# A change to a kernel

A Trainium2 kernel in raw Bass. Each change is traced through the code before it is run; then its result is given, and at the end why.

## The inputs

From the reference program:

~~~python
D_MODEL = 1024
BATCH = 1
SEQ = 512
DEPTH = 1
D_MIX = 2 * D_MODEL
SSD_INNER = D_MIX // 2
SSD_HEAD_DIM = 64
SSD_HEADS = SSD_INNER // SSD_HEAD_DIM
SSD_GROUPS = 2
SSD_HEADS_PER_GROUP = SSD_HEADS // SSD_GROUPS
SSD_STATE = 128
CONV_WIDTH = 4
CONV_DIM = SSD_INNER + 2 * SSD_GROUPS * SSD_STATE
CHUNK = 128
POOL_WINDOWS = (2, 4, 8, 16)
POOL_WIDTH = D_MIX - SSD_INNER
POOL_GROUP_DIM = POOL_WIDTH // len(POOL_WINDOWS)
IN_PROJ_DIM = SSD_INNER + CONV_DIM + SSD_HEADS + POOL_WIDTH
MEM_LEN = 256
XATTN_HEADS = 4
XATTN_HEAD_DIM = D_MODEL // XATTN_HEADS
D_FF = int(math.ceil((8 * D_MODEL / 3) / 256) * 256)
EPS = 1e-6
DEPTH_2 = 2
CHUNK_2 = 64
Q_BLOCK = 128
N_MIXERS = 2
HEAD_DIM = 128
N_MEM = 256
MEM_HEADS = 4
MEM_WIDTH = MEM_HEADS * HEAD_DIM
MIX_WIDTH = 2 * D_MODEL
CONV_WIDTH_2 = MIX_WIDTH - MEM_WIDTH
CONV_KERNEL = 31
ATT_HEADS = (MIX_WIDTH - MEM_WIDTH) // HEAD_DIM
ATT_WIDTH = ATT_HEADS * HEAD_DIM
IDX_HEADS = 8
IDX_DIM = 64
TOPK_MAX = 256
NEG = -1e30
def setup_inputs(seed=0):
    out = dict(first_inputs(seed))
    for name, value in second_inputs(seed + 1).items():
        if name != "x":
            out[name + "_2"] = value
    return out
def setup_inputs(seed=0):
    import zlib
    import numpy as np
    out = dict(_drawn_inputs(seed))
    spreads = {}
    factors = {'conv_b': 2.897,
     'd_skip': 5.67,
     'ssd_norm': 4.102,
     'pool_scale': 4.26,
     'xattn_norm': 8.0,
     'mem_norm': 8.0,
     'ffn_norm': 3.824,
     'mem_2': 3.003,
     'mem_ln_g_2': 8.0,
     'mem_ln_b_2': 8.0,
     'a_conv_b_2': 8.0,
     'a_ln_g_2': 5.576,
     'a_ln_b_2': 8.0,
     'a_w_mkv_2': 3.614,
     'a_post_b_2': 4.059,
     'b_w_mkv_2': 4.921,
     'b_post_b_2': 5.681}
    for name, (base, spread) in spreads.items():
        noise = np.random.default_rng([zlib.crc32(name.encode()), seed]).standard_normal(out[name].shape)
        drawn = base * np.exp(spread * noise) if base else spread * noise
        out[name] = __import__('jax').numpy.asarray(drawn.astype(out[name].dtype))
    for name, factor in factors.items():
        out[name] = (out[name] * factor).astype(out[name].dtype)
    return out
~~~

## The kernel

This version passes the check below. Parts that the changes do not touch are left out, as marked.

~~~python
from contextlib import ExitStack
import numpy as np
import concourse.bass as bass
from concourse import mybir
ALU = mybir.AluOpType
ACT = mybir.ActivationFunctionType
AX = mybir.AxisListType
F32 = mybir.dt.float32
F32R = mybir.dt.float32r
P = 128
D = 1024
DT = D // P
T = 512
TT = T // P
MEM = 256
MT = MEM // P
KT = 8
WC = 256
# ... lines 19 to 31 left out
PAD = 15
# ... lines 33 to 36 left out
CT_ = CW // P
TAPS = 31
MH_ = 4
# ... lines 40 to 48 left out
    at, n = {}, 0
    for name, size in sizes:
        at[name] = n
        n += size
    return at, n
# ... lines 54 to 60 stand in the diff
def mem_step_tasks(layer, n):
    return ([(f"mv{layer}_{n // 2 - 1}", 1)] if n >= 2 and n % 2 == 0 else []) + \
           ([(f"ms{layer}_{n // 2}", 2)] if n < 8 and n % 2 == 0 else []) + \
# ... lines 64 to 68 left out
TASKS, N_TASKS = plan(
    [("params", 2), ("mem1", 4), ("x", DT), ("stat1", 1), ("xbcT", XS + GROUPS), ("acs", 1), ("cb", 2), ("abc0", 4)]
# ... lines 71 to 79 stand in the diff
    + [("mean_b", 1), ("var_b", 1), ("out", 8)])
CONV_FROM, CONV_TO = TASKS["ms0_0"], TASKS["a_mean"]
BANK, BEFORE, CONV_BEFORE = [], [], []
# ... lines 83 to 103 left out
COL = {}
# ... lines 105 to 110 left out
def program(nc, A, out):
    with ExitStack() as ctx:
        def sem(name):
            return ctx.enter_context(nc.semaphore(name))
        top = [nc.sbuf_base + 31 & ~31]
        ctx.enter_context(nc.sbuf_tensor("sbuf_map", [P, (nc.sbuf_usable_end - top[0]) // 4 - 16], F32))
        end = nc.sbuf_usable_end
        def at(name, shape, offset, dt=F32):
            return nc.alloc_sbuf_tensor_at(name, shape, dt, offset=offset)
        def region(nbytes):
            o = top[0]
            top[0] = o + (nbytes + 31) // 32 * 32
            assert top[0] <= end, top
            return o
        KB = 1024
        hT = at("hT", [P, DT, T], region(16 * KB))
# ... lines 127 to 133 stand in the diff
        y_lo = at("y_lo", [P, 12, T], rY + 24 * KB, F32R)
        rM = region(16 * KB)
        m_hi = at("m_hi", [P, DT, MEM], rM, F32R)
        m_lo = at("m_lo", [P, DT, MEM], rM + 8 * KB, F32R)
        rK = region(16 * KB)
# ... lines 139 to 144 stand in the diff
        ones = at("ones", [P, P], region(512))
        tri = at("tri", [P, P], region(512))
        cols = at("cols", [P, N_COLS], region(4 * N_COLS))
        eps = at("eps", [P, 2], region(8))
# ... lines 149 to 151 left out
        rstd = at("rstd", [P, T], rN)
        mean = at("mean", [P, T], rN + 2 * KB)
        nring = at("nring", [P, 2, T], rN + 4 * KB)
# ... lines 155 to 157 left out
        mstat = at("mstat", [P, 64], rSm)
        ROW = PAD + T + 1
# ... lines 160 to 184 left out
        qT = at("qT", [P, DT, T], rS)
        pT = at("pT", [P, MT, XH_, T], rS + 16 * KB)
# ... lines 187 to 195 stand in the diff
        cacc = at("cacc", [P, 2, T], rY + 26112 + 16 * KB)
        assert CT_ * (HP + T) * 4 <= 26112
        gates = at("gates", [P, 16, T], rS)
# ... lines 199 to 224 left out
        g_bank = ctx.enter_context(nc.psum_tensor("g_bank", [P, 4, T], F32))
        t_bank = ctx.enter_context(nc.psum_tensor("t_bank", [P, 4, T], F32))
        in_small, in_x, in_mem1, in_mem2 = sem("in_small"), sem("in_x"), sem("in_mem1"), sem("in_mem2")
# ... lines 228 to 231 left out
        w_used = sem("w_used")
        g_free = [sem("g_free0"), sem("g_free1")]
        t_ready = sem("t_ready")
        t_free = [sem(f"t_free{i}") for i in range(4)]
# ... lines 236 to 240 left out
        sq_ready, sq_used = sem("sq_ready"), sem("sq_used")
        std_ready = sem("std_ready")
        nt_ready, nhi_ready, nlo_ready = sem("nt_ready"), sem("nhi_ready"), sem("nlo_ready")
# ... lines 244 to 251 left out
        mvar_root, m2_t = sem("mvar_root"), sem("m2_t")
# ... lines 253 to 259 left out
        h_done = sem("h_done")
        q_ready, mx_ready, e_ready, p_ready, pT_ready = sem("q_ready"), sem("mx_ready"), sem("e_ready"), sem("p_ready"), sem("pT_ready")
# ... lines 262 to 268 stand in the diff
        qm_ready, gate_ready = sem("qm_ready"), sem("gate_ready")
        mm_max, mm_exp, mm_prob, mm_pT, mm_o = sem("mm_max"), sem("mm_exp"), sem("mm_prob"), sem("mm_pT"), sem("mm_o")
# ... lines 271 to 277 left out
        col = {n: (lambda c: (lambda k: cols[:, c + k:c + k + 1]))(c) for n, c in COL.items()}
        def w_cols(name, c0, k0=0):
            w = A[name][0]
            return lambda c: w[k0 * P:(k0 + KT) * P, bass.ds(c0 + c, WC)].rearrange("(k p) c -> p k c", p=P)
        block = ctx.enter_context(nc.Block())
        @block.sync
        def _(sp):
# ... lines 285 to 290 left out
            def stream(base, n, src, step=WC):
                def one(j, par, c, wait=True):
                    if wait:
                        slot_free(j)
                    load(j, par, src(c))
                if base < 2 or n < 4:
                    for i in range(n):
                        one(base + i, (base + i) % 2, i * step, base + i >= 2)
                    return
                with sp.Fori(0, n // 2) as t:
                    for i in range(2):
                        one(t * 2 + (base + i), (base + i) % 2, t * (2 * step) + i * step)
                for i in range(n // 2 * 2, n):
                    one(base + i, (base + i) % 2, i * step)
# ... lines 305 to 318 left out
            sp.dma_start(x_nat[:], A["x"][0].rearrange("(m p) d -> p m d", p=P)).then_inc(in_x, 16)
            for i, n in enumerate(("dt_bias", "a_log", "d_skip")):
                sp.dma_start(bc[:, i, :], A[n][0].partition_broadcast(P)).then_inc(in_bc, 16)
# ... lines 322 to 327 left out
            stream(JOBS["v"], 4, w_cols("w_in", V0))
            stream(JOBS["z"], 4, w_cols("w_in", Z0))
            j = JOBS["pool"]
# ... lines 331 to 343 stand in the diff
                base = JOBS[f"gu{c}"]
                with sp.Fori(0, n // 2) as t:
                    for i in range(2):
                        par = (base + i) % 2
                        slot_free(t * 2 + (base + i))
                        for h in range(2):
                            src = gu[:, :, bass.ds(t * (2 * P) + (h * D_FF + (f0 + i) * P), P)]
                            sp.dma_start(w_raw[:, par, :, h * P:(h + 1) * P], src).then_inc(w_loaded[par], 16)
# ... lines 352 to 399 left out
            def link(ins):
                pool_n[0] += 1
                ins.then_inc(pool_chain, 1)
                pool.wait_ge(pool_chain, pool_n[0])
# ... lines 404 to 443 left out
        def _(pe):
# ... lines 445 to 448 left out
            def products_T(par, hi, lo, kt=KT, n=T, k0=0, x0=0, pair=None):
                pair = par if pair is None else pair
                for f in range(2):
                    for k in range(kt):
                        ws = slice(f * P, (f + 1) * P)
                        for q, (ww, xx) in enumerate(((w_hi, hi), (w_hi, lo), (w_lo, hi))):
                            xk = xx(x0 + k) if callable(xx) else xx[:, x0 + k, 0:n]
                            last = nc.tensor.matmul(g_bank[:, 2 * pair + f, 0:n], ww[:, par, k0 + k, ws], xk,
                                                    start=(k == 0 and q == 0), stop=(k == kt - 1 and q == 2))
                return last
            def products_as_ready(j, hi, lo, wait, kt=KT, k0=0):
                par = j % 2
                slot(j, par, j // 2)
                for k in range(kt):
                    wait(k)
                    for f in range(2):
                        ws = slice(f * P, (f + 1) * P)
                        for q, (ww, xx) in enumerate(((w_hi, hi), (w_hi, lo), (w_lo, hi))):
                            last = nc.tensor.matmul(g_bank[:, 2 * par + f, :], ww[:, par, k, ws], xx[:, k0 + k, :],
                                                    start=(k == 0 and q == 0), stop=(k == kt - 1 and q == 2))
                last.then_inc(w_used, 1)
            def products_nat(par, hi, lo, mt, n=WC):
                for m in range(mt):
                    for k in range(KT):
                        for q, (xx, ww) in enumerate(((hi, w_hi), (hi, w_lo), (lo, w_hi))):
                            last = nc.tensor.matmul(g_bank[:, 2 * par + m // 2, m % 2 * WC:m % 2 * WC + n],
                                                    xx[:, k, m * P:(m + 1) * P], ww[:, par, k, 0:n],
                                                    start=(k == 0 and q == 0), stop=(k == KT - 1 and q == 2))
                return last
            def jobs(base, n, work):
                def one(j, par, free):
                    slot(j, par, free)
                    work(par).then_inc(w_used, 1)
                if base < 2 or n < 4:
                    for i in range(n):
                        j = base + i
                        one(j, j % 2, j // 2 if j >= 2 else None)
                    return
                with pe.Fori(0, n // 2) as t:
                    for i in range(2):
                        one(t * 2 + (base + i), (base + i) % 2, t + (base + i) // 2)
                for i in range(n // 2 * 2, n):
                    one(base + i, (base + i) % 2, (base + i) // 2)
            def bank(i):
                if BEFORE[i]:
                    pe.wait_ge(t_free[BANK[i]], BEFORE[i])
                return t_bank[:, BANK[i], :]
            def statistic(i, n, src, base, used):
                b = bank(i)
                for k in range(n):
                    pe.wait_ge(base[0], base[1] + k + 1)
                    last = nc.tensor.matmul(b, ones[:], src(k), start=(k == 0), stop=(k == n - 1))
                    if used is not None and k < n - 1:
                        last.then_inc(used, 1)
# ... lines 503 to 508 stand in the diff
            for s in range(4):
                n = SET_ROWS[s]
                last = nc.tensor.transpose(b[:, s * P:s * P + n], p_rows[0:n, s, :], ident[0:n, 0:n])
            last.then_inc(t_ready, 1)
            b = bank(1)
            n = SET_ROWS[4]
            nc.tensor.transpose(b[:, 0:n], p_rows[0:n, 4, :], ident[0:n, 0:n]).then_inc(t_ready, 1)
            pe.wait_ge(mem1_n, MT)
# ... lines 517 to 587 left out
            for c in range(CHUNKS):
# ... lines 589 to 601 left out
                for g in range(GROUPS):
# ... lines 603 to 606 left out
                    last.then_inc(t_ready, 1)
# ... lines 608 to 612 left out
                for g in range(2):
                    b = bank(TASKS[f"yT{c}"] + g)
                    for q in range(4):
                        k = 4 * g + q
# ... lines 617 to 626 stand in the diff
                pe.wait_ge(p_ready, m + 1)
                for mm in range(MT):
                    b = bank(TASKS[f"pT1_{m}"] + mm)
                    for h in range(XH_):
                        last = nc.tensor.transpose(b[:, h * P:(h + 1) * P], pr[:, m % 2, h, mm * P:(mm + 1) * P], ident[:])
                    last.then_inc(t_ready, 1)
            for m in range(TT):
                for q in range(2):
                    b = bank(TASKS[f"s1_{m}"] + q)
                    for i in range(2):
                        h = 2 * q + i
                        for kk in range(2):
                            last = nc.tensor.matmul(b[:, i * MEM:(i + 1) * MEM], qT[:, 2 * h + kk, m * P:(m + 1) * P],
                                                    k1[:, 2 * h + kk, :], start=(kk == 0), stop=(kk == 1))
# ... lines 641 to 646 stand in the diff
                b = bank(TASKS["pv1"] + i)
                for mm in range(MT):
# ... lines 649 to 677 stand in the diff
            jobs(JOBS["a_qm"], 2, lambda par: products_T(par, x_hi, x_lo))
            def mem_step(layer, n):
                kT, vn = k_m[layer], v_m[layer]
                if n >= 2 and n % 2 == 0:
# ... lines 682 to 688 left out
                    last.then_inc(t_ready, 1)
                if n < 8 and n % 2 == 0:
                    m = n // 2
                    pe.wait_ge(qm_ready, 2 * layer + 2)
                    for q in range(2):
# ... lines 694 to 698 left out
                        last.then_inc(t_ready, 1)
                if n % 2:
                    m = n // 2
                    pe.wait_ge(mm_prob, 4 * layer + m + 1)
                    for mm in range(MT):
                        b = bank(TASKS[f"mp{layer}_{m}"] + mm)
# ... lines 705 to 710 stand in the diff
            mem_step(0, 8)
            statistic(TASKS["a_mean"], CT_, lambda k: hc[:, k, HP:HP + T], (conv_done, 0), None)
            statistic(TASKS["a_var"], CT_, sq, (csq_ready, 0), csq_used)
            products_as_ready(JOBS["a_out"], x_hi, x_lo, lambda k: pe.wait_ge(yf_lo, 4 + k + 1))
            jobs(JOBS["a_out"] + 1, 4 - 1, lambda par: products_T(par, x_hi, x_lo))
            products_as_ready(JOBS["a_out"] + 4, ya_hi, ya_lo, lambda k: pe.wait_ge(yf_lo, min(12 + k + 1, 16)))
# ... lines 717 to 721 left out
            products_as_ready(JOBS["b_qi"], x_hi, x_lo, lambda k: pe.wait_ge(nlo_ready, 4 * DT + k + 1))
# ... lines 723 to 780 left out
        def _(act):
            def copy(o, i, scale=1.0):
                return nc.scalar.activation(o, i, ACT.Copy, scale=scale)
            def ready(i):
                act.wait_ge(t_ready, i + 1)
                return t_bank[:, BANK[i], :]
# ... lines 787 to 789 left out
            def link(ins):
                act_n[0] += 1
                ins.then_inc(act_chain, 1)
                act.wait_ge(act_chain, act_n[0])
            def squares(n, used0, ready_wait):
                for k in range(n):
                    ready_wait(k)
                    if k >= 2:
                        act.wait_ge(sq_used, used0 + k - 1)
                    nc.scalar.activation(nring[:, k % 2, :], hT[:, k, :], ACT.Square).then_inc(sq_ready, 1)
# ... lines 800 to 837 left out
            def norm_hi(base, k):
                act.wait_ge(nt_ready, base + k + 1)
                copy(x_hi[:, k, :], nring[:, k % 2, :]).then_inc(nhi_ready, 1)
# ... lines 841 to 936 left out
            for g in range(4):
                act.wait_ge(pool_group, g + 1)
                for f in range(2):
                    copy(y_hi[:, 2 * g + f, :], g_bank[:, 2 * ((j + 1 + g) % 2) + f, :], col["pool_scale"](2 * g + f)).then_inc(yp_hi, 1)
            for c in range(CHUNKS):
                act.wait_ge(y_ready, c + 1)
                link(nc.scalar.activation(xdd[:], y_nat[:], ACT.Square, accum_out=ysum[:, c, 0:1]))
                nc.scalar.activation(ysum[:, c, 1:2], ysum[:, c, 0:1], ACT.Sqrt, bias=eps[:, 0:1], scale=1.0 / SSD_INNER).then_inc(ysq_ready, 1)
# ... lines 945 to 947 left out
                copy(y_nat[:], y_nat[:], ysum[:, c, 0:1]).then_inc(yn_ready, 1)
                for g in range(2):
                    b = ready(TASKS[f"yT{c}"] + g)
# ... lines 951 to 967 stand in the diff
                    b = ready(i)
# ... lines 969 to 974 stand in the diff
                    act.wait_ge(t_ready, TASKS[f"pT1_{m - 2}"] + 2)
                for q in range(2):
                    i = TASKS[f"s1_{m}"] + q
                    b = ready(i)
                    for s in range(2):
                        h = 2 * q + s
                        last = nc.scalar.activation(pr[:, m % 2, h, :], b[:, s * MEM:(s + 1) * MEM], ACT.Exp,
                                                    bias=sst[:, m, 1, h:h + 1], scale=1.0 / 16, accum_out=sst[:, m, 2, h:h + 1])
                    link(last)
                    act.nop().then_inc(t_free[BANK[i]], 1)
# ... lines 985 to 1036 stand in the diff
                    act.wait_ge(w_used, t * 2 + (JOBS["a_glu"] + i + 1))
                    nc.scalar.activation(nring[:, i, :], g_bank[:, 2 * par + 1, :], ACT.Sigmoid).then_inc(glu_s, 1)
            def qm_evac(layer, i, base):
                j = base + i
                act.wait_ge(w_used, j + 1)
                link(copy(qmT[:, 2 * i:2 * i + 2, :], g_bank[:, 2 * (j % 2):2 * (j % 2) + 2, :]))
                act.nop().then_inc(g_free[j % 2], 1)
                act.nop().then_inc(qm_ready, 1)
            def gate_evac(j, tile):
                act.wait_ge(w_used, j + 1)
                link(nc.scalar.activation(gates[:, tile:tile + 2, :], g_bank[:, 2 * (j % 2):2 * (j % 2) + 2, :], ACT.Silu))
                act.nop().then_inc(g_free[j % 2], 1)
                act.nop().then_inc(gate_ready, 1)
            def mem_step(layer, n):
# ... lines 1051 to 1057 left out
                if n < 8 and n % 2 == 0:
# ... lines 1059 to 1062 left out
                    for q in range(2):
                        i = TASKS[f"ms{layer}_{m}"] + q
                        b = ready(i)
                        for s in range(2):
                            h = 2 * q + s
                            last = nc.scalar.activation(prm[:, h, :], b[:, s * MEM:(s + 1) * MEM], ACT.Exp,
                                                        bias=mst[:, 4 * layer + m, 1, h:h + 1], scale=float(P) ** -0.5,
# ... lines 1070 to 1119 left out
            for k in range(CT_):
                act.wait_ge(cn_ready, k + 1)
                nc.scalar.activation(hc[:, k, HP:HP + T], hc[:, k, HP:HP + T], ACT.Silu, bias=col["a_ln_b"](k),
                                     scale=col["a_ln_g"](k)).then_inc(cs_ready, 1)
                if k:
                    y_part(k - 1)
            y_part(CT_ - 1)
            def layer_norm(name, layer, last_norm):
                mean_of(f"mean_{name}", D)
# ... lines 1129 to 1135 stand in the diff
                        nc.scalar.activation(x_hi[:, k, :], hT[:, k, :], ACT.Identity, bias=col["a_post_b"](k)).then_inc(nhi_ready, 1)
            layer_norm("a", 0, False)
            for n in range(2):
                j = JOBS["b_qi"] + n
                act.wait_ge(w_used, j + 1)
                link(copy(qiT[:, 2 * n:2 * n + 2, :], g_bank[:, 2 * (j % 2):2 * (j % 2) + 2, :]))
                act.nop().then_inc(g_free[j % 2], 1)
            j = JOBS["b_k"]
            act.wait_ge(w_used, j + 1)
# ... lines 1145 to 1218 left out
        def _(dve):
            v = nc.vector
            chain = [0]
            def link(ins, behind=0):
                ins.then_inc(dve_chain, 1)
                chain[0] = chain[0] + 1
                dve.wait_ge(dve_chain, chain[0] - behind)
            def done(ins, *signals):
                link(ins)
                for s in signals:
                    dve.nop().then_inc(s, 1)
            def ready(i):
                dve.wait_ge(t_ready, i + 1)
                return t_bank[:, BANK[i], :]
            def loop(n, per):
                start = chain[0]
                class Loop:
                    def __enter__(self):
                        self.f = dve.Fori(0, n)
                        t = self.f.__enter__()
                        chain[0] = t * per + start
                        return t
                    def __exit__(self, *e):
                        self.f.__exit__(*e)
                        chain[0] = start + n * per
                return Loop()
            def add_to_residual(base, n=4):
                for i in range(n):
                    j = base + i
                    dve.wait_ge(w_used, j + 1)
                    for f in range(2):
                        k = 2 * i + f
                        ins = v.tensor_tensor(hT[:, k, :], hT[:, k, :], g_bank[:, 2 * (j % 2) + f, :], ALU.add)
                        if f == 0:
                            ins.then_inc(h_done, 1)
                        else:
                            done(ins, h_done, g_free[j % 2])
            def rms_apply(nth, gain):
                base = nth * DT
                dve.wait_ge(std_ready, nth + 1)
                link(v.reciprocal(rstd[:], rstd[:]))
                for k in range(DT):
                    if k >= 2:
                        dve.wait_ge(nlo_ready, base + k - 1)
                    v.scalar_tensor_tensor(nring[:, k % 2, :], hT[:, k, :], gain(k), rstd[:], ALU.mult, ALU.mult).then_inc(nt_ready, 1)
                    if k:
                        rms_lo(base, k - 1)
                rms_lo(base, DT - 1)
# ... lines 1267 to 1393 left out
            for c in range(CHUNKS):
# ... lines 1395 to 1446 left out
                for g in range(2):
                    r = TASKS[f"yT{c}"] + g
                    b = ready(r)
                    for q in range(4):
                        k = 4 * g + q
                        dve.wait_ge(ys_hi, 8 * c + 4 * g + 4)
                        ins = v.scalar_tensor_tensor(x_lo[:, k, c * P:(c + 1) * P], b[:, q * P:(q + 1) * P], col["ssd_norm"](k),
                                                     x_hi[:, k, c * P:(c + 1) * P].bitcast(F32), ALU.mult, ALU.subtract)
                        if q < 3:
# ... lines 1456 to 1463 stand in the diff
                    ins = v.reduce_max(sst[:, m, 0, 2 * q:2 * q + 2], b, AX.X)
                link(ins)
# ... lines 1466 to 1475 left out
            for i in range(8):
                r = TASKS["pv1"] + i
# ... lines 1478 to 1514 stand in the diff
                f0 += n
                add_to_residual(JOBS[f"down{c}"])
            def final_lo(k):
                dve.wait_ge(nhi_ready, 3 * DT + k + 1)
                v.tensor_tensor(x_lo[:, k, :], hT[:, k, :], x_hi[:, k, :].bitcast(F32), ALU.subtract).then_inc(nlo_ready, 1)
            dve.wait_ge(std_ready, 4)
            link(v.reciprocal(rstd[:], rstd[:]))
            for k in range(DT):
                v.scalar_tensor_tensor(hT[:, k, :], hT[:, k, :], col["final_norm"](k), rstd[:], ALU.mult, ALU.mult).then_inc(nt_ready, 1)
# ... lines 1524 to 1597 left out
            def y_rest(k):
                dve.wait_ge(yf_hi, (k + 4) % 16 + 1)
                if k < 8:
                    src, hi, lo = gates[:, k, :], x_hi[:, k, :], x_lo[:, k, :]
# ... lines 1602 to 1743 left out
~~~

## The check

Each version is built for the chip and then run in the instruction-level simulator with its race detector on. The run must end, and the outputs must be finite and agree with the reference within bounds. A version can fail by a data race, a semaphore race, a deadlock, NaN or inf, wrong values, a read of memory that it has not written, or a refusal by the build. The simulator fills memory that was never written with NaN and refuses most reads of bytes that still belong to an earlier tile.

## Change 1, to the kernel above

~~~diff
--- before.py
+++ after.py
@@ -54,7 +54,7 @@
 FF_CHUNKS = [8, 8, 6]
 JOBS, N_JOBS = plan(
     [("kv1_k", 4), ("kv1_v", 4), ("xbc", 6), ("dt", 1), ("v", 4), ("z", 4), ("pool", 1), ("wo_pool", 4),
-     ("wo_ssd", 4), ("q1", 4), ("wo1", 4), ("kva_k", 2), ("kva_v", 2)]
+     ("wo_ssd", 4), ("q1", 4), ("kva_k", 2), ("kva_v", 2), ("wo1", 4)]
     + [x for c, n in enumerate(FF_CHUNKS) for x in ((f"gu{c}", n), (f"down{c}", 4))]
     + [("kvb_k", 2), ("kvb_v", 2), ("a_glu", CT_), ("a_qm", 2), ("a_gate", 8), ("a_out", 8),
        ("b_qi", 2), ("b_k", 1), ("b_v", 1), ("b_q", 6), ("b_qm", 2), ("b_gate", 8), ("b_out", 8)])
@@ -71,9 +71,9 @@
     + [t for c in range(CHUNKS) for t in
        ([(f"state{c}", 2)] * (c < CHUNKS - 1) + [(f"yoff{c}", 2)] * (c > 0) + [(f"ydiag{c}", 2)]
         + [(f"abc{c + 1}", 4)] * (c < CHUNKS - 1) + [(f"yT{c}", 2)])]
-    + [("stat2", 1)]
+    + [("mem2", 4), ("stat2", 1)]
     + [t for m in range(TT) for t in ([(f"s1_{m}", 2)] + ([(f"pT1_{m - 1}", 2)] if m else []))] + [(f"pT1_{TT - 1}", 2)]
-    + [("pv1", 8), ("mem2", 4), ("stat3", 1), ("stat4", 1)]
+    + [("pv1", 8), ("stat3", 1), ("stat4", 1)]
     + [t for n in range(9) for t in mem_step_tasks(0, n)] + [("a_mean", 1), ("a_var", 1), ("mean_a", 1), ("var_a", 1)]
     + [("idx", 8 * 3)] + [t for j in range(10) for t in unit_step_tasks(j) + (mem_step_tasks(1, j - 2) if j >= 2 else [])]
     + [t for u in (10, 11, 12) for t in unit_step_tasks(u)] + mem_step_tasks(1, 8)
@@ -127,7 +127,8 @@
         w_raw = at("w_raw", [P, 2, KT, WC], region(16 * KB))
         w_hi = at("w_hi", [P, 2, KT, WC], region(16 * KB), F32R)
         w_lo = at("w_lo", [P, 2, KT, WC], region(16 * KB), F32R)
-        x_hi = at("x_hi", [P, DT, T], region(16 * KB), F32R)
+        rX = region(16 * KB)
+        x_hi = at("x_hi", [P, DT, T], rX, F32R)
         x_lo = at("x_lo", [P, DT, T], region(16 * KB), F32R)
         rY = region(48 * KB)
         y_hi = at("y_hi", [P, 12, T], rY, F32R)
@@ -139,6 +140,8 @@
         k1 = at("k1", [P, DT, MEM], rK)
         v1 = at("v1", [P, MT, D], rK + 8 * KB)
         k_m = [at(f"k_m{i}", [P, MH_, MEM], rK + 8 * KB * i) for i in range(2)]
+        k_t, v_t = at("k_t", [P, MH_, MEM], rX + 8 * KB), at("v_t", [P, MT, MH_ * P], rX + 12 * KB)
+        kv_tmp, kv_home = at("kv_tmp", [P, 4, T], rX + 8 * KB), at("kv_home", [P, 4, T], rK)
         v_m = [at(f"v_m{i}", [P, MT, MH_ * P], rK + 8 * KB * i + 4 * KB) for i in range(2)]
         rS = region(41 * KB)
         ident = at("ident", [P, P], region(512))
@@ -187,9 +190,11 @@
         pr = at("pr", [P, 2, XH_, MEM], rY + 16 * KB)
         mem2 = at("mem2", [P, MT, D], rY + 40 * KB)
         sst = at("sst", [P, TT, 4, XH_], rSm)
-        m2ring = at("m2ring", [P, 2, MEM], rS)
+        m2ring = at("m2ring", [P, 2, MEM], rS + 16 * KB + 16 * ROW)
         sg = at("sg", [P, 2, T], rS)
         ga = at("ga", [P, 2, T], rS + 4 * KB)
+        gs = at("gs", [P, 2, T], rS + 8 * KB)
+        us = at("us", [P, 2, T], rS + 12 * KB)
         HP = TAPS - 1
         hc = at("hc", [P, CT_, HP + T], rY)
         ya_lo = at("ya_lo", [P, 8, T], rY + 26112, F32R)
@@ -262,7 +267,7 @@
         o_hi, o_lo = sem("o_hi"), sem("o_lo")
         mem2_n, m2_hi, m2_lo, mvar = sem("mem2_n"), sem("m2_hi"), sem("m2_lo"), sem("mvar")
         sg_ready, ga_ready, ff_hi, ff_lo = sem("sg_ready"), sem("ga_ready"), sem("ff_hi"), sem("ff_lo")
-        kv_ready = sem("kv_ready")
+        kv_ready, kv_moved, gs_ready = sem("kv_ready"), sem("kv_moved"), sem("gs_ready")
         out_done = [sem("out_done0"), sem("out_done1")]
         kb_used = sem("kb_used")
         glu_s, conv_done, pads_a = sem("glu_s"), sem("conv_done"), sem("pads_a")
@@ -331,13 +336,17 @@
             slot_free(j)
             load(j, j % 2, A["pool_w"][0].rearrange("g (k p) c -> p (g k) c", p=P))
             stream(JOBS["wo_pool"], 4, w_cols("w_out_mix", 0, 8))
-            stream(JOBS["wo_ssd"], 4, w_cols("w_out_mix", 0))
-            stream(JOBS["q1"], 4, w_cols("w_q", 0))
+            stream(JOBS["wo_ssd"], 2, w_cols("w_out_mix", 0))
             sp.wait_ge(y_ready, CHUNKS)
             sp.dma_start(mem2[:], A["mem_2"][0].rearrange("(m p) d -> p m d", p=P)).then_inc(in_mem2, 16)
-            stream(JOBS["wo1"], 4, w_cols("w_o", 0))
+            stream(JOBS["wo_ssd"] + 2, 2, w_cols("w_out_mix", 2 * WC))
+            stream(JOBS["q1"], 4, w_cols("w_q", 0))
             stream(JOBS["kva_k"], 2, w_cols("a_w_mkv_2", 0))
             stream(JOBS["kva_v"], 2, w_cols("a_w_mkv_2", MH_ * P))
+            stream(JOBS["wo1"], 4, w_cols("w_o", 0))
+            sp.wait_ge(kv_ready, 1)
+            sp.wait_ge(t_ready, TASKS[f"s1_{TT - 1}"] + 2)
+            sp.dma_start(kv_home[:], kv_tmp[:]).then_inc(kv_moved, 16)
             f0 = 0
             for c, n in enumerate(FF_CHUNKS):
                 gu = A["w_gate_up"][0].rearrange("(k p) c -> p k c", p=P)
@@ -503,6 +512,16 @@
                 last.then_inc(t_ready, 1)
             def sq(k):
                 return nring[:, k % 2, :]
+            def squares_sum(i, nth, k0, k1):
+                if k0 == 0:
+                    bank(i)
+                for k in range(k0, k1):
+                    pe.wait_ge(sq_ready, nth * DT + k + 1)
+                    last = nc.tensor.matmul(t_bank[:, BANK[i], :], ones[:], sq(k), start=(k == 0), stop=(k == DT - 1))
+                    if k < DT - 1:
+                        last.then_inc(sq_used, 1)
+                    else:
+                        last.then_inc(t_ready, 1)
             pe.wait_ge(const_ready, 1)
             pe.wait_ge(in_small, 16 * sum(len(s) for s in PARAM_SETS))
             b = bank(0)
@@ -617,10 +636,20 @@
                         last = nc.tensor.transpose(b[:, q * P:(q + 1) * P], yv[:, k * P:(k + 1) * P], ident[:])
                     last.then_inc(t_ready, 1)
             products_as_ready(JOBS["wo_ssd"], x_hi, x_lo, lambda k: pe.wait_ge(ys_lo, 8 * (CHUNKS - 1) + k + 1))
-            jobs(JOBS["wo_ssd"] + 1, 4 - 1, lambda par: products_T(par, x_hi, x_lo))
-            statistic(TASKS["stat2"], DT, sq, (sq_ready, 8), sq_used)
-            products_as_ready(JOBS["q1"], x_hi, x_lo, lambda k: pe.wait_ge(nlo_ready, DT + k + 1))
-            jobs(JOBS["q1"] + 1, 4 - 1, lambda par: products_T(par, x_hi, x_lo))
+            pe.wait_ge(mem2_n, MT)
+            for i in range(4):
+                b = bank(TASKS["mem2"] + i)
+                for kk in range(2):
+                    for m in range(MT):
+                        last = nc.tensor.transpose(b[:, kk * MEM + m * P:kk * MEM + (m + 1) * P],
+                                                   mem2[:, m, (2 * i + kk) * P:(2 * i + kk + 1) * P], ident[:])
+                last.then_inc(t_ready, 1)
+            for i in range(1, 4):
+                jobs(JOBS["wo_ssd"] + i, 1, lambda par: products_T(par, x_hi, x_lo))
+                squares_sum(TASKS["stat2"], 1, 2 * i - 2, 2 * i)
+            products_as_ready(JOBS["q1"], y_hi, y_lo, lambda k: pe.wait_ge(nlo_ready, DT + k + 1))
+            squares_sum(TASKS["stat2"], 1, 6, 8)
+            jobs(JOBS["q1"] + 1, 4 - 1, lambda par: products_T(par, y_hi, y_lo))
             pe.wait_ge(q_ready, DT)
             pe.wait_ge(v1_ready, 4)
             def p_T(m):
@@ -641,6 +670,12 @@
                     last.then_inc(t_ready, 1)
                 if m:
                     p_T(m - 1)
+                if m == 0:
+                    pe.wait_ge(m2_lo, DT)
+                if m < 2:
+                    jobs(JOBS["kva_k"] + m, 1, lambda par: products_T(par, m_hi, m_lo, n=MEM))
+                else:
+                    jobs(JOBS["kva_k"] + m, 1, lambda par: products_nat(par, m_hi, m_lo, MT))
             p_T(TT - 1)
             pe.wait_ge(pT_ready, MT * TT)
             for i in range(8):
@@ -649,29 +684,26 @@
                     last = nc.tensor.matmul(b, v1[:, mm, i * P:(i + 1) * P], pT[:, mm, i // 2, :], start=(mm == 0), stop=(mm == 1))
                 last.then_inc(t_ready, 1)
             products_as_ready(JOBS["wo1"], y_hi, y_lo, lambda k: pe.wait_ge(o_lo, k + 1))
-            pe.wait_ge(mem2_n, MT)
-            for i in range(4):
-                b = bank(TASKS["mem2"] + i)
-                for kk in range(2):
-                    for m in range(MT):
-                        last = nc.tensor.transpose(b[:, kk * MEM + m * P:kk * MEM + (m + 1) * P],
-                                                   mem2[:, m, (2 * i + kk) * P:(2 * i + kk + 1) * P], ident[:])
-                last.then_inc(t_ready, 1)
-            jobs(JOBS["wo1"] + 1, 3, lambda par: products_T(par, y_hi, y_lo))
-            statistic(TASKS["stat3"], DT, sq, (sq_ready, 16), sq_used)
-            pe.wait_ge(m2_lo, DT)
-            jobs(JOBS["kva_k"], 2, lambda par: products_T(par, m_hi, m_lo, n=MEM))
-            jobs(JOBS["kva_v"], 2, lambda par: products_nat(par, m_hi, m_lo, MT))
+            for i in range(1, 4):
+                jobs(JOBS["wo1"] + i, 1, lambda par: products_T(par, y_hi, y_lo))
+                squares_sum(TASKS["stat3"], 2, 2 * i - 2, 2 * i)
             products_as_ready(JOBS["gu0"], x_hi, x_lo, lambda k: pe.wait_ge(nlo_ready, 2 * DT + k + 1))
+            squares_sum(TASKS["stat3"], 2, 6, 8)
             f0 = 0
             for c, n in enumerate(FF_CHUNKS):
                 first = 1 if c == 0 else 0
                 jobs(JOBS[f"gu{c}"] + first, n - first, lambda par: products_T(par, x_hi, x_lo))
                 products_as_ready(JOBS[f"down{c}"], y_hi, y_lo, lambda k: pe.wait_ge(ff_lo, f0 + k + 1), kt=n)
-                jobs(JOBS[f"down{c}"] + 1, 3, lambda par: products_T(par, y_hi, y_lo, kt=n))
+                if c < 2:
+                    jobs(JOBS[f"down{c}"] + 1, 3, lambda par: products_T(par, y_hi, y_lo, kt=n))
+                else:
+                    for i in range(1, 4):
+                        jobs(JOBS[f"down{c}"] + i, 1, lambda par: products_T(par, y_hi, y_lo, kt=n))
+                        squares_sum(TASKS["stat4"], 3, 2 * i - 2, 2 * i)
                 f0 += n
-            statistic(TASKS["stat4"], DT, sq, (sq_ready, 24), sq_used)
-            jobs(JOBS["kvb_k"], 2, lambda par: products_T(par, m_hi, m_lo, n=MEM))
+            jobs(JOBS["kvb_k"], 1, lambda par: products_T(par, m_hi, m_lo, n=MEM))
+            squares_sum(TASKS["stat4"], 3, 6, 8)
+            jobs(JOBS["kvb_k"] + 1, 1, lambda par: products_T(par, m_hi, m_lo, n=MEM))
             jobs(JOBS["kvb_v"], 2, lambda par: products_nat(par, m_hi, m_lo, MT))
             products_as_ready(JOBS["a_glu"], x_hi, x_lo, lambda k: pe.wait_ge(nlo_ready, 3 * DT + k + 1))
             jobs(JOBS["a_glu"] + 1, CT_ - 1, lambda par: products_T(par, x_hi, x_lo))
@@ -705,6 +737,7 @@
                         for h in range(MH_):
                             last = nc.tensor.transpose(b[:, h * P:(h + 1) * P], prm[:, h, mm * P:(mm + 1) * P], ident[:])
                         last.then_inc(t_ready, 1)
+            pe.wait_ge(kv_moved, 16)
             for n in range(8):
                 jobs(JOBS["a_gate"] + n, 1, lambda par: products_T(par, x_hi, x_lo))
                 mem_step(0, n)
@@ -951,17 +984,27 @@
                     for q in range(4):
                         k = 4 * g + q
                         copy(x_hi[:, k, c * P:(c + 1) * P], b[:, q * P:(q + 1) * P], col["ssd_norm"](k)).then_inc(ys_hi, 1)
-            squares(DT, DT - 1, lambda k: act.wait_ge(h_done, 8 + k + 1))
+            act.wait_ge(mvar, 1)
+            nc.scalar.activation(mstat[:, 52:54], mstat[:, 52:54], ACT.Sqrt, bias=eps[:, 1:2]).then_inc(mvar_root, 1)
+            for i in range(4):
+                b = ready(TASKS["mem2"] + i)
+                for kk in range(2):
+                    k = 2 * i + kk
+                    act.wait_ge(m2_t, k + 1)
+                    copy(m_hi[:, k, :], m2ring[:, k % 2, :]).then_inc(m2_hi, 1)
+            def square(nth, k):
+                if k >= 2:
+                    act.wait_ge(sq_used, nth * (DT - 1) + k - 1)
+                nc.scalar.activation(nring[:, k % 2, :], hT[:, k, :], ACT.Square).then_inc(sq_ready, 1)
+            def raw_hi_and_square(nth, h0, gain, hi):
+                for i in range(4):
+                    for k in (2 * i, 2 * i + 1):
+                        act.wait_ge(h_done, h0 + k + 1)
+                        copy(hi[:, k, :], hT[:, k, :], gain(k)).then_inc(nhi_ready, 1)
+                    for k in (2 * i, 2 * i + 1):
+                        square(nth, k)
+            raw_hi_and_square(1, 8, col["xattn_norm"], y_hi)
             root(TASKS["stat2"])
-            for k in range(DT):
-                norm_hi(DT, k)
-            for i in range(4):
-                j = JOBS["q1"] + i
-                act.wait_ge(w_used, j + 1)
-                last = copy(qT[:, 2 * i:2 * i + 2, :], g_bank[:, 2 * (j % 2):2 * (j % 2) + 2, :])
-                link(last)
-                act.nop().then_inc(g_free[j % 2], 1)
-                act.nop().then_inc(q_ready, 2)
             def p_T(m):
                 for mm in range(MT):
                     i = TASKS[f"pT1_{m}"] + mm
@@ -969,6 +1012,15 @@
                     copy(pT[:, mm, :, m * P:(m + 1) * P], b.rearrange("p (h q) -> p h q", h=XH_)).then_inc(pT_ready, 1)
                     act.wait_ge(pT_ready, 2 * m + mm + 1)
                     act.nop().then_inc(t_free[BANK[i]], 1)
+            def kv_evac(j, values, i, k_, v_):
+                act.wait_ge(w_used, j + 1)
+                if values:
+                    link(copy(v_[:, :, i * WC:(i + 1) * WC], g_bank[:, 2 * (j % 2), :].rearrange("p (m c) -> p m c", m=MT)))
+                else:
+                    link(copy(k_[:, 2 * i:2 * i + 2, :], g_bank[:, 2 * (j % 2):2 * (j % 2) + 2, 0:MEM]))
+                act.nop().then_inc(g_free[j % 2], 1)
+                if values and i:
+                    act.nop().then_inc(kv_ready, 1)
             for m in range(TT):
                 act.wait_ge(mx_ready, m + 1)
                 if m >= 2:
@@ -985,52 +1037,41 @@
                 act.nop().then_inc(e_ready, 1)
                 if m:
                     p_T(m - 1)
+                kv_evac(JOBS["kva_k"] + m, m // 2, m % 2, k_t, v_t)
             p_T(TT - 1)
             for i in range(8):
                 b = ready(TASKS["pv1"] + i)
                 copy(y_hi[:, i, :], b).then_inc(o_hi, 1)
-            act.wait_ge(mvar, 1)
-            nc.scalar.activation(mstat[:, 52:54], mstat[:, 52:54], ACT.Sqrt, bias=eps[:, 1:2]).then_inc(mvar_root, 1)
             for i in range(4):
-                b = ready(TASKS["mem2"] + i)
-                for kk in range(2):
-                    k = 2 * i + kk
-                    act.wait_ge(m2_t, k + 1)
-                    copy(m_hi[:, k, :], m2ring[:, k % 2, :]).then_inc(m2_hi, 1)
-            squares(DT, 2 * (DT - 1), lambda k: act.wait_ge(h_done, 16 + k + 1))
+                for k in (2 * i, 2 * i + 1):
+                    if k == 4:
+                        act.wait_ge(kv_moved, 16)
+                    act.wait_ge(h_done, 16 + k + 1)
+                    copy(x_hi[:, k, :], hT[:, k, :], col["ffn_norm"](k)).then_inc(nhi_ready, 1)
+                for k in (2 * i, 2 * i + 1):
+                    square(2, k)
             root(TASKS["stat3"])
-            for k in range(DT):
-                norm_hi(2 * DT, k)
-            def kv(layer, jk, jv):
-                for i in range(2):
-                    j = jk + i
-                    act.wait_ge(w_used, j + 1)
-                    link(copy(k_m[layer][:, 2 * i:2 * i + 2, :], g_bank[:, 2 * (j % 2):2 * (j % 2) + 2, 0:MEM]))
-                    act.nop().then_inc(g_free[j % 2], 1)
-                for i in range(2):
-                    j = jv + i
-                    act.wait_ge(w_used, j + 1)
-                    link(copy(v_m[layer][:, :, i * WC:(i + 1) * WC], g_bank[:, 2 * (j % 2), :].rearrange("p (m c) -> p m c", m=MT)))
-                    act.nop().then_inc(g_free[j % 2], 1)
-                act.nop().then_inc(kv_ready, 1)
-            kv(0, JOBS["kva_k"], JOBS["kva_v"])
             f0 = 0
             for c, n in enumerate(FF_CHUNKS):
                 with act.Fori(0, n // 2) as t:
                     for i in range(2):
                         tile = t * 2 + (f0 + i)
-                        par = (JOBS[f"gu{c}"] + i) % 2
-                        act.wait_ge(w_used, t * 2 + (JOBS[f"gu{c}"] + i + 1))
-                        nc.scalar.activation(sg[:, i, :], g_bank[:, 2 * par, :], ACT.Silu).then_inc(sg_ready, 1)
+                        act.wait_ge(gs_ready, tile + 1)
+                        nc.scalar.activation(sg[:, i, :], gs[:, i, :], ACT.Silu).then_inc(sg_ready, 1)
                         act.wait_ge(ga_ready, tile + 1)
                         copy(y_hi[:, bass.ds(t * 2 + i, 1), :], ga[:, i:i + 1, :]).then_inc(ff_hi, 1)
                 f0 += n
-            squares(DT, 3 * (DT - 1), lambda k: act.wait_ge(h_done, 24 + 2 * 8 + k + 1))
+            for k in range(DT):
+                act.wait_ge(h_done, 24 + 2 * 8 + k + 1)
+                square(3, k)
+            kv_evac(JOBS["kvb_k"], 0, 0, k_m[1], v_m[1])
             root(TASKS["stat4"])
             for k in range(DT):
-                act.wait_ge(nt_ready, 3 * DT + k + 1)
+                act.wait_ge(nt_ready, DT + k + 1)
                 copy(x_hi[:, k, :], hT[:, k, :]).then_inc(nhi_ready, 1)
-            kv(1, JOBS["kvb_k"], JOBS["kvb_v"])
+                if k in (1, 3, 5):
+                    n = (k + 1) // 2
+                    kv_evac(JOBS["kvb_k"] + n, n // 2, n % 2, k_m[1], v_m[1])
             with act.Fori(0, CT_ // 2) as t:
                 for i in range(2):
                     par = (JOBS["a_glu"] + i) % 2
@@ -1129,7 +1170,7 @@
                 centred_squares(lambda k: hT[:, k, :], DT, CT_ + DT * layer, (CT_ - 1) + (DT - 1) * layer)
                 root_of(f"var_{name}", D)
                 for k in range(DT):
-                    act.wait_ge(nt_ready, (4 + layer) * DT + k + 1)
+                    act.wait_ge(nt_ready, (2 + layer) * DT + k + 1)
                     if last_norm:
                         nc.scalar.activation(hT[:, k, :], hT[:, k, :], ACT.Identity, bias=col["b_post_b"](k)).then_inc(fin_ready, 1)
                     else:
@@ -1456,8 +1497,58 @@
                             ins.then_inc(ys_lo, 1)
                         else:
                             done(ins, ys_lo, t_free[BANK[r]])
-            add_to_residual(JOBS["wo_ssd"])
-            rms_apply(1, col["xattn_norm"])
+            dve.wait_ge(in_mem2, 16)
+            for m in range(MT):
+                for h in range(2):
+                    link(v.bn_stats(mstat[:, 8 + 12 * m + 6 * h:14 + 12 * m + 6 * h], mem2[:, m, h * 512:(h + 1) * 512]))
+                link(v.bn_aggr(mstat[:, 40 + 2 * m:42 + 2 * m], mstat[:, 8 + 12 * m:20 + 12 * m].rearrange("p (a b) -> p a b", a=2)))
+                link(v.tensor_copy(mstat[:, 52 + m:53 + m], mstat[:, 41 + 2 * m:42 + 2 * m]))
+            dve.nop().then_inc(mvar, 1)
+            dve.wait_ge(mvar_root, 1)
+            link(v.reciprocal(mstat[:, 54:56], mstat[:, 52:54]))
+            for m in range(MT):
+                v.tensor_scalar(mem2[:, m, :], mem2[:, m, :], mstat[:, 40 + 2 * m:41 + 2 * m], mstat[:, 54 + m:55 + m],
+                                ALU.subtract, ALU.mult).then_inc(mem2_n, 1)
+            def m2_lo_part(k):
+                dve.wait_ge(m2_hi, k + 1)
+                v.tensor_tensor(m_lo[:, k, :], m2ring[:, k % 2, :], m_hi[:, k, :].bitcast(F32), ALU.subtract).then_inc(m2_lo, 1)
+            for k in range(DT):
+                r = TASKS["mem2"] + k // 2
+                b = ready(r)[:, k % 2 * MEM:(k % 2 + 1) * MEM]
+                if k >= 2:
+                    dve.wait_ge(m2_lo, k - 1)
+                done(v.tensor_scalar(m2ring[:, k % 2, :], b, col["mem_ln_g"](k), col["mem_ln_b"](k), ALU.mult, ALU.add),
+                     m2_t, *([t_free[BANK[r]]] * (k % 2)))
+                if k:
+                    m2_lo_part(k - 1)
+            m2_lo_part(DT - 1)
+            def residual_and_lo(base, nth, gain, hi, lo):
+                for i in range(4):
+                    j = base + i
+                    dve.wait_ge(w_used, j + 1)
+                    for f in range(2):
+                        k = 2 * i + f
+                        ins = v.tensor_tensor(hT[:, k, :], hT[:, k, :], g_bank[:, 2 * (j % 2) + f, :], ALU.add)
+                        if f == 0:
+                            ins.then_inc(h_done, 1)
+                        else:
+                            done(ins, h_done, g_free[j % 2])
+                    for k in (2 * i, 2 * i + 1):
+                        dve.wait_ge(nhi_ready, nth * DT + k + 1)
+                        v.scalar_tensor_tensor(lo[:, k, :], hT[:, k, :], gain(k), hi[:, k, :].bitcast(F32),
+                                               ALU.mult, ALU.subtract).then_inc(nlo_ready, 1)
+            residual_and_lo(JOBS["wo_ssd"], 1, col["xattn_norm"], y_hi, y_lo)
+            dve.wait_ge(std_ready, 2)
+            link(v.reciprocal(rstd[:], rstd[:]))
+            for i in range(4):
+                j = JOBS["q1"] + i
+                dve.wait_ge(w_used, j + 1)
+                for f in range(2):
+                    ins = v.tensor_tensor(qT[:, 2 * i + f, :], g_bank[:, 2 * (j % 2) + f, :], rstd[:], ALU.mult)
+                    if f == 0:
+                        ins.then_inc(q_ready, 1)
+                    else:
+                        done(ins, q_ready, g_free[j % 2])
             def scores_max(m):
                 for q in range(2):
                     b = ready(TASKS[f"s1_{m}"] + q).rearrange("p (h k) -> p h k", h=2)
@@ -1478,37 +1569,20 @@
                 b = ready(r)
                 dve.wait_ge(o_hi, i + 1)
                 done(v.tensor_tensor(y_lo[:, i, :], b, y_hi[:, i, :].bitcast(F32), ALU.subtract), o_lo, t_free[BANK[r]])
-            dve.wait_ge(in_mem2, 16)
-            for m in range(MT):
-                for h in range(2):
-                    link(v.bn_stats(mstat[:, 8 + 12 * m + 6 * h:14 + 12 * m + 6 * h], mem2[:, m, h * 512:(h + 1) * 512]))
-                link(v.bn_aggr(mstat[:, 40 + 2 * m:42 + 2 * m], mstat[:, 8 + 12 * m:20 + 12 * m].rearrange("p (a b) -> p a b", a=2)))
-                link(v.tensor_copy(mstat[:, 52 + m:53 + m], mstat[:, 41 + 2 * m:42 + 2 * m]))
-            dve.nop().then_inc(mvar, 1)
-            dve.wait_ge(mvar_root, 1)
-            link(v.reciprocal(mstat[:, 54:56], mstat[:, 52:54]))
-            for m in range(MT):
-                v.tensor_scalar(mem2[:, m, :], mem2[:, m, :], mstat[:, 40 + 2 * m:41 + 2 * m], mstat[:, 54 + m:55 + m],
-                                ALU.subtract, ALU.mult).then_inc(mem2_n, 1)
-            def m2_lo_part(k):
-                dve.wait_ge(m2_hi, k + 1)
-                v.tensor_tensor(m_lo[:, k, :], m2ring[:, k % 2, :], m_hi[:, k, :].bitcast(F32), ALU.subtract).then_inc(m2_lo, 1)
-            for k in range(DT):
-                r = TASKS["mem2"] + k // 2
-                b = ready(r)[:, k % 2 * MEM:(k % 2 + 1) * MEM]
-                done(v.tensor_scalar(m2ring[:, k % 2, :], b, col["mem_ln_g"](k), col["mem_ln_b"](k), ALU.mult, ALU.add),
-                     m2_t, *([t_free[BANK[r]]] * (k % 2)))
-                m2_lo_part(k)
-            add_to_residual(JOBS["wo1"])
-            rms_apply(2, col["ffn_norm"])
+            residual_and_lo(JOBS["wo1"], 2, col["ffn_norm"], x_hi, x_lo)
+            dve.wait_ge(std_ready, 3)
+            link(v.reciprocal(rstd[:], rstd[:]))
             f0 = 0
             for c, n in enumerate(FF_CHUNKS):
-                with loop(n // 2, 2) as t:
+                with loop(n // 2, 4) as t:
                     for i in range(2):
                         par = (JOBS[f"gu{c}"] + i) % 2
                         tile = t * 2 + (f0 + i + 1)
+                        dve.wait_ge(w_used, t * 2 + (JOBS[f"gu{c}"] + i + 1))
+                        v.tensor_tensor(gs[:, i, :], g_bank[:, 2 * par, :], rstd[:], ALU.mult).then_inc(gs_ready, 1)
+                        done(v.tensor_tensor(us[:, i, :], g_bank[:, 2 * par + 1, :], rstd[:], ALU.mult), g_free[par])
                         dve.wait_ge(sg_ready, tile)
-                        done(v.tensor_tensor(ga[:, i, :], sg[:, i, :], g_bank[:, 2 * par + 1, :], ALU.mult), ga_ready, g_free[par])
+                        done(v.tensor_tensor(ga[:, i, :], sg[:, i, :], us[:, i, :], ALU.mult), ga_ready)
                         dve.wait_ge(ff_hi, tile)
                         d = bass.ds(t * 2 + i, 1)
                         v.tensor_tensor(y_lo[:, d, :], ga[:, i:i + 1, :], y_hi[:, d, :].bitcast(F32), ALU.subtract).then_inc(ff_lo, 1)
~~~

### Trace

1. Hunks in diff order.
   - JOBS: `kva_k`, `kva_v` go ahead of `wo1`.
   - TASKS: `mem2` moves from after `pv1` to before `stat2`.
   - SBUF: `k_t`/`v_t`/`kv_tmp` alias x_hi bytes 8-16 KB; `kv_home` sits at rK; `m2ring` moves to rS+16 KB+16*ROW; `gs`, `us` at rS+8 KB and rS+12 KB.
   - Semaphores `kv_moved`, `gs_ready`.
   - SP: new stream order, earlier mem2 load, SBUF-to-SBUF copy.
   - PE: `squares_sum` in pieces; mem2 transposes earlier; q1 reads y_hi/y_lo; kva jobs between score tiles; `kv_moved` wait.
   - ACT: raw scaled hi copies, `kv_evac`, Silu from `gs`, shifted `nt_ready` counts.
   - DVE: mem2 work first, `residual_and_lo`, rstd applied after q1 and gate/up, loop step 4.

2. Job numbers and parity. The list gives kv1 0-7, xbc 8, dt 14, v 15, z 19, pool 23, wo_pool 24, wo_ssd 28, q1 32, kva_k 36, kva_v 38, wo1 40, gu0 44. SP streams 28, 29, mem2, 30, 31, 32-35, 36-39, 40-43. PE runs 28, 29-31, 32-35, 36-39 (one per m), 40-43, 44. The orders agree. All bases keep even parity, so `j // 2` still counts earlier frees of each pair.

3. Task order. PE issues mem2 (4), stat2, s1_0, s1_1, pT1_0, and so on, then pv1, stat3, stat4. This is the new TASKS order. stat2 stays open through jobs 30-32, but those write `g_bank`; no other t_bank task is issued before its `last.then_inc(t_ready, 1)`.

4. Can the mem2 part deadlock? SP waits `y_ready, CHUNKS` after loading 28 and 29; the weights for v, z, pool and wo_pool are already streamed. DVE after its last yT waits `in_mem2`, computes statistics, and incs `mvar`. ACT has finished its `ys_hi` copies and takes the root. DVE normalises and PE sees `mem2_n` = 2 after job 28, which needed only ys_lo. DVE drains job 28 only after m_lo, and PE does not need that bank before job 30. No cycle appears.

5. The m2ring lag. At k=2 DVE waits `m2_lo` >= 1; `m2_lo_part(0)` was issued at k=1, and it waited `m2_hi` >= 1, so ACT has read slot 0 too. At k=7 it waits 6, from part 5 issued at k=6. `t_free` is incremented once, on odd k. The ring lies at rS+24832..26880 (ROW = 528), under pT. The first pT write needs task pT1_0, which PE issues after `pe.wait_ge(m2_lo, DT)`. Earlier SSD tenants are past, since the first transpose follows the last ys_lo.

6. Does mem2 land too early? It occupies rY+40..48 KB, y_lo tiles 8-11. wo_pool with 8 tiles reaches only rY+40 KB. The old load also sat behind the q1 stream, which pushed it later; now only `y_ready` orders it. Which SSD buffers lie at rY+40 KB is in left-out lines, so this cannot be settled; the printed lines show no collision. q1's y_hi/y_lo tiles 0-7 cover rY..16 KB and 24..40 KB, clear of mem2 and of pr (16..24 KB).

7. mstat and sst share rSm (256 bytes each). mstat's last reads are the DVE normalisations that precede `mem2_n`; sst is first written in `scores_max`, later on DVE. ACT's root finished at `mvar_root`. Closed.

8. Interleaved squares, nth=1. ACT copies y_hi 0,1, squares 0,1, copies 2,3; square 2 waits sq_used 7+1, incremented by PE's piece (0,2) after job 29. h_done for tiles 2,3 needs job 29 only. Job 30 needs pair 0 freed by DVE i=0, whose hi copies precede. Before q1, PE consumes squares 4,5, which need job 30's drain. ACT copies 6,7 after squares 4,5 (sq_used 10 and 11, from piece (2,4)), then q1's last nlo comes. Square 7 waits 13, from k=5. Piece (6,8) follows job 32 and precedes jobs 33-35, so rstd exists before DVE must free job 32 for job 34. No cycle. Reuse of slots 0,1 in the next nth follows `root`, which needs the whole sum.

9. q1 numerics. h*gain is split hi/lo, multiplied, then `qT = g_bank * rstd`. rstd is per token on the free axis, equal on all partitions through the ones matmul, so the factor commutes with the contraction. `q_ready` reaches 8, as before. One PSUM input and one SBUF input is legal for VectorE, which the Trainium skill's PSUM page limits to one PSUM tensor.

10. kva. At m=0 PE issues s1_0, then job 36 after `m2_lo` = 8; pair 0 was freed by DVE on job 34. ACT does exp 0, then drains 36 into k_t. At m=1 PE does s1_1, pT of 0, job 37; ACT does exp 1, pT 0, drains 37. At m=3 job 39 gives `kv_ready`. Each ACT wait is on PE or DVE work that needs no later ACT work. Job 43's slot needs only job 39, so SP's stream of wo1 does not block ahead of `kv_ready`.

11. The copy to kv_home. Bytes: k_t 4 KB then v_t 4 KB, matching k_m0 at rK and v_m0 at rK+4 KB. The source is ordered by `kv_ready` after `link`. The target overlays k1, whose last reader signals `t_ready` at s1_3 + 2. v1 at rK+8 KB is untouched. ACT waits `kv_moved` 16 at k == 4 before rewriting x_hi tile 4, and PE waits it before `mem_step(0, ...)`. Only one DMA uses that semaphore. Would the wait deadlock? SP needs only kva and s1, both before pv1. `kv_ready` >= 1 can be met only by layer 0, since layer 1 comes after.

12. stat3. Job 40, 41, piece (0,2), through 43, then gu0's job 44 and piece (6,8), then jobs 45 onward: the same shape as step 8. `h_done` base is 16, sq_used base 14, nlo base 16; nhi counts are 8 each for nth 0-3. All agree.

13. FFN loop. Each i has two `done` calls with one link each, so 4 per trip matches `loop(n // 2, 4)`. gs slot i is rewritten after DVE waited the sg_ready of the previous use; us is read by a linked multiply; sg is rewritten by ACT only after a gs issued behind that link; ga only after `ff_hi`. The pair is freed after us completes, with gs ahead of it on strict-FIFO VectorE. gs/us overlay qT, whose last reads precede pv1.

14. stat4 and kvb. h_done threshold is 40+k+1, with 48 in all. kvb_k 0 needs pair 0 from down2's job 2; ACT drains it after the squares while PE sums 6,7. kvb evacuations at k=1,3,5 give n=1,2,3; PE's jobs need only prior drains. `nt_ready` is now 8 from rms_apply(0), then final at DT+k+1 and layers at (2+layer)*DT: two norms removed, two multiples of 8 removed. Consistent, provided left-out lines do not wait on it elsewhere.

15. Weighing. No counted wait, bank, or alias shows a fault. The riskiest new access is the x_hi-aliased k_t/v_t staging and its copy over k1, closed by `sp.wait_ge(t_ready, TASKS[f"s1_{TT - 1}"] + 2)` and `act.wait_ge(kv_moved, 16)`. The residue is step 6, where unseen tenants of rY+40 KB could race. The forecast is a pass.

Verdict before the run: it passes the check (chance of passing: 80 in 100).

### Result

The version read memory that it had not written, or went out of bounds.

~~~text
RuntimeError: Attempt to read data for sbuf tensor kv_tmp_65 (id: 23) accessed memory that's potentially conflicting with
  - k_t_63 (line 119, 
~~~

## Trying a fix

The message refuses a read made through `kv_tmp`, because its bytes conflict with the tensor `k_t`; it is cut after "line 119,", so further entries are unseen. ACT's `kv_evac` writes `k_t` at rX+8 KB and `v_t` at rX+12 KB. SP then reads the whole 8 KB through a third handle, `kv_tmp`, in `sp.dma_start(kv_home[:], kv_tmp[:])`, which change 1 added. The waits order that read, but the bytes still belong to the tensors that wrote them. The target repeats the slip: `kv_home` would own bytes that attention reads as `k_m[0]` and `v_m[0]`. The repair has to read and write under the owning names. Copying `k_t` to `k_m[0]` and `v_t` to `v_m[0]` does so at both ends and keeps the staging. Two DMAs add 32, so both waits on `kv_moved` must ask for 32.

~~~diff
--- before.py
+++ after.py
@@ -142,5 +142,4 @@
         k_m = [at(f"k_m{i}", [P, MH_, MEM], rK + 8 * KB * i) for i in range(2)]
         k_t, v_t = at("k_t", [P, MH_, MEM], rX + 8 * KB), at("v_t", [P, MT, MH_ * P], rX + 12 * KB)
-        kv_tmp, kv_home = at("kv_tmp", [P, 4, T], rX + 8 * KB), at("kv_home", [P, 4, T], rK)
         v_m = [at(f"v_m{i}", [P, MT, MH_ * P], rK + 8 * KB * i + 4 * KB) for i in range(2)]
         rS = region(41 * KB)
@@ -347,5 +346,6 @@
             sp.wait_ge(kv_ready, 1)
             sp.wait_ge(t_ready, TASKS[f"s1_{TT - 1}"] + 2)
-            sp.dma_start(kv_home[:], kv_tmp[:]).then_inc(kv_moved, 16)
+            sp.dma_start(k_m[0][:], k_t[:]).then_inc(kv_moved, 16)
+            sp.dma_start(v_m[0][:], v_t[:]).then_inc(kv_moved, 16)
             f0 = 0
             for c, n in enumerate(FF_CHUNKS):
@@ -738,5 +738,5 @@
                             last = nc.tensor.transpose(b[:, h * P:(h + 1) * P], prm[:, h, mm * P:(mm + 1) * P], ident[:])
                         last.then_inc(t_ready, 1)
-            pe.wait_ge(kv_moved, 16)
+            pe.wait_ge(kv_moved, 32)
             for n in range(8):
                 jobs(JOBS["a_gate"] + n, 1, lambda par: products_T(par, x_hi, x_lo))
@@ -1046,5 +1046,5 @@
                 for k in (2 * i, 2 * i + 1):
                     if k == 4:
-                        act.wait_ge(kv_moved, 16)
+                        act.wait_ge(kv_moved, 32)
                     act.wait_ge(h_done, 16 + k + 1)
                     copy(x_hi[:, k, :], hT[:, k, :], col["ffn_norm"](k)).then_inc(nhi_ready, 1)
~~~

Each DMA now reads the tensor that ACT wrote and writes the tensor that the memory attention reads; shapes and dtypes match pairwise, 4 KB each. Only the full 32 shows that both have landed, and both waiters ask for it, so their shared semaphore is safe. No space is added. The remaining risk is a fault later in the kernel, in the feed-forward loop, the last norm or a left-out count, which the first refusal could have hidden. Chance of passing: 83 in 100.

The patched version passed the check.

The run confirms that `k_m[0][:], k_t[:]` and `v_m[0][:], v_t[:]`, with both waits at 32, pass the check; the patched version was not run on a chip. The same bytes move between the same addresses, so the patch satisfies the ownership rule rather than altering what the program computes: it quiets the check and removes no fault that a chip is shown to meet. It gives up the single transfer and keeps the staging. The destination's new names were not tested alone, so they are not proven necessary.

## Why change 1 failed

The rule that decides the case stands in the check's own text: most reads of bytes that still belong to an earlier tile are refused. For most reads, data must therefore be read under the tensor that wrote it, however well the read is ordered. Before the change, ACT's `kv` wrote straight into `k_m[layer]` and `v_m[layer]`, the names that `mem_step` takes, and no third name came between them.

The bytes were right already: 4 KB plus 4 KB, with the evacuations ordered by `link` before `kv_ready`. A chip addresses bytes, not names, so this read alone would likely do no harm there; that was not run.

The trace in hindsight. Step 11 went wrong. "Bytes: k_t 4 KB then v_t 4 KB, matching k_m0 at rK and v_m0 at rK+4 KB" settles addresses and assumes that equal bytes make a legal read. It never asked who writes `kv_tmp` under that name, nor under which name the copied bytes are read later.

Step 15 named this staging as the riskiest access, then closed it with ordering waits, which answer a race but not ownership. Its "No counted wait, bank, or alias shows a fault" was false for the `kv_tmp` alias. Step 2's "All bases keep even parity" is also false as written, though harmless: by its own list v is at 15, z at 19 and pool at 23. If step 8's "whose hi copies precede" means that the copies come before pair 0 is freed, it is false too, and also harmless: in `residual_and_lo` the second add of a job is followed by `done(ins, h_done, g_free[j % 2])`, and only then does VectorE wait on `nhi_ready`.

Step 6's open worry about mem2's early load did not stop the patched version, which keeps that load unchanged. Its "now only `y_ready` orders it" is too strong: the load also follows, in SP's program order, the slot waits of jobs 28 and 29.

To carry over. When a change adds an alias that covers other tensors' bytes, check that the name read is the name written, and where the alias is the target of a copy, check the later reader of the destination too; correct addresses and waits do not satisfy this simulator.
